# A change to a kernel

A Trainium2 kernel in raw Bass for eight cores. Each change is traced through the code before it is run; then its result is given, and at the end why.

## The inputs

From the reference program:

~~~python
D_MODEL = 1024
BATCH = 4
SEQ = 4096
DEPTH = 1
N_Q_HEADS = 8
N_KV_HEADS = 2
HEAD_DIM = 64
ATTN_WIDTH = N_Q_HEADS * HEAD_DIM
KV_WIDTH = N_KV_HEADS * HEAD_DIM
WINDOW = 128
BLOCK = 128
ROPE_DIM = HEAD_DIM // 4
ROPE_THETA = 500000.0
SSM_WIDTH = D_MODEL // 2
SSM_GROUP = 16
N_SSM_GROUPS = SSM_WIDTH // SSM_GROUP
SSM_STATE = 64
N_DIRS = 2
DT_MIN = 1e-3
DT_MAX = 1e-1
MIX_WIDTH = ATTN_WIDTH + SSM_WIDTH
IN_WIDTH = ATTN_WIDTH + 2 * KV_WIDTH + SSM_WIDTH
D_FF = 2816
CONV_WIDTH = 3
EPS = 1e-6
F32 = jnp.float32
def setup_inputs(seed: int = 0) -> dict:
    key = jax.random.key(seed)
    ks = jax.random.split(key, 24)
    G, P, C = N_SSM_GROUPS, SSM_STATE, SSM_GROUP
    nrm = lambda k, shape: jax.random.normal(k, shape, dtype=F32)
    x = nrm(ks[0], (BATCH, SEQ, D_MODEL))
    norm_mix_g = 1.0 + 0.02 * nrm(ks[1], (DEPTH, D_MODEL))
    w_in = nrm(ks[2], (DEPTH, D_MODEL, IN_WIDTH)) * D_MODEL ** -0.5
    n_idx = jnp.arange(P, dtype=F32)
    a_re = -0.5 + 0.01 * nrm(ks[3], (DEPTH, N_DIRS, G, P))
    a_im = math.pi * n_idx + 0.01 * nrm(ks[4], (DEPTH, N_DIRS, G, P))
    log_step = jax.random.uniform(ks[5], (DEPTH, N_DIRS, G), dtype=F32,
                                  minval=math.log(DT_MIN), maxval=math.log(DT_MAX))
    b_re = nrm(ks[6], (DEPTH, N_DIRS, G, P, C)) * (2.0 * C) ** -0.5
    b_im = nrm(ks[7], (DEPTH, N_DIRS, G, P, C)) * (2.0 * C) ** -0.5
    c_re = nrm(ks[8], (DEPTH, N_DIRS, G, C, P)) * P ** -0.5
    c_im = nrm(ks[9], (DEPTH, N_DIRS, G, C, P)) * P ** -0.5
    d_skip = 0.5 * nrm(ks[10], (DEPTH, G, C))
    w_glu = nrm(ks[11], (DEPTH, SSM_WIDTH, SSM_WIDTH)) * SSM_WIDTH ** -0.5
    sink = 0.5 * nrm(ks[12], (DEPTH, N_Q_HEADS))
    norm_attn_g = 1.0 + 0.02 * nrm(ks[13], (DEPTH, ATTN_WIDTH))
    norm_ssm_g = 1.0 + 0.02 * nrm(ks[14], (DEPTH, SSM_WIDTH))
    w_out = nrm(ks[15], (DEPTH, MIX_WIDTH, D_MODEL)) * MIX_WIDTH ** -0.5
    norm_ffn_g = 1.0 + 0.02 * nrm(ks[16], (DEPTH, D_MODEL))
    w_up = nrm(ks[17], (DEPTH, D_MODEL, 2 * D_FF)) * D_MODEL ** -0.5
    conv_w = nrm(ks[18], (DEPTH, CONV_WIDTH, 2 * D_FF)) * CONV_WIDTH ** -0.5
    conv_b = 0.02 * nrm(ks[19], (DEPTH, 2 * D_FF))
    w_down = nrm(ks[20], (DEPTH, D_FF, D_MODEL)) * D_FF ** -0.5
    norm_final_g = 1.0 + 0.02 * nrm(ks[21], (D_MODEL,))
    return {"x": x, "norm_mix_g": norm_mix_g, "w_in": w_in, "a_re": a_re, "a_im": a_im,
            "log_step": log_step, "b_re": b_re, "b_im": b_im, "c_re": c_re, "c_im": c_im,
            "d_skip": d_skip, "w_glu": w_glu, "sink": sink, "norm_attn_g": norm_attn_g,
            "norm_ssm_g": norm_ssm_g, "w_out": w_out, "norm_ffn_g": norm_ffn_g, "w_up": w_up,
            "conv_w": conv_w, "conv_b": conv_b, "w_down": w_down, "norm_final_g": norm_final_g}
~~~

## The kernel

This version passes the check below. Parts that the changes do not touch are left out, as marked.

~~~python
import contextlib
import numpy as np
import concourse.bass as bass
import concourse.mybir as mybir
from concourse.bass_utils import run_bass_kernel_spmd
F32 = mybir.dt.float32
BF16 = mybir.dt.bfloat16
I32 = mybir.dt.int32
ALU = mybir.AluOpType
AF = mybir.ActivationFunctionType
ADD, SUB, MUL, MIN, MAX = ALU.add, ALU.subtract, ALU.mult, ALU.min, ALU.max
D = 1024
# ... lines 13 to 17 left out
NQKV_G = 5
# ... lines 19 to 39 left out
class Area:
    def __init__(self, nc, lo_kb, hi_kb):
        self.nc, self.cur = nc, SB_BASE + int(lo_kb * 1024)
        self.hi = min(SB_END, SB_BASE + int(hi_kb * 1024))
    def alloc(self, name, shape, dt):
        nbytes = int(np.prod(shape[1:])) * (2 if dt == BF16 else 4)
        nbytes = (nbytes + 63) // 64 * 64
        assert self.cur + nbytes <= self.hi, (name, shape, self.cur, nbytes, self.hi)
        t = self.nc.alloc_sbuf_tensor_at(name, list(shape), dt, offset=self.cur)
        self.cur += nbytes
        return t
    def pair(self, name, shape, dt, n=2):
        return [self.alloc(f"{name}{i}", shape, dt) for i in range(n)]
# ... lines 53 to 59 left out
        before, self.emptied[i] = self.emptied[i], emptied_by
# ... lines 61 to 63 left out
def build_once(known):
# ... lines 65 to 70 left out
    win_d = din("w_in", [D, 1280])
    gains_d = din("gains", [1, 3584])
    gcol_d = din("gcol", [128, 12])
# ... lines 74 to 101 left out
    def semaphore(name):
        return stack.enter_context(nc.semaphore(name))
    pe_done, dve_done, act_done, pool_done = (semaphore(n) for n in ("pe_done", "dve_done", "act_done", "pool_done"))
# ... lines 105 to 115 left out
    def dve_at(*key):
        return ev.at("dve", key)
    def act_at(*key):
        return ev.at("act", key)
    def pool_at(*key):
        return ev.at("pool", key)
    fixed = Area(nc, 0, 5.5)
# ... lines 123 to 135 left out
    gcol = fixed.alloc("gcol", [128, 12], F32)
    nst = fixed.alloc("nst", [128, 3, 32], F32)
    stat = fixed.alloc("stat", [128, 128], F32)
    bbar = Area(nc, 5.5, 9.5).alloc("bbar", [128, 2, 512], F32)
    g_fin = Area(nc, 5.5, 9.5).alloc("g_fin", [128, D], F32)
    ncraw = Area(nc, 9.5, 13.5).alloc("ncraw", [128, 2, 512], F32)
    wglu_bf = Area(nc, 9.5, 13.5).alloc("wglu_bf", [128, 4, 512], BF16)
    braw = Area(nc, 13.5, 17.5).alloc("braw", [128, 2, 512], F32)
    g_ffn = Area(nc, 13.5, 17.5).alloc("g_ffn", [128, D], F32)
    g_att = Area(nc, 17.5, 19.5).alloc("g_att", [128, 512], F32)
    ysJ = Area(nc, 53.5, 87.5).alloc("ysJ", [128, 4, 8, NO], F32)
    uJ = Area(nc, 55.5, 87.5).alloc("uJ", [128, 4, 8, NA], BF16)
    prm_area = Area(nc, 196.25, 207.8)
    prm = prm_area.alloc("prm", [128, 21, 32], F32)
    (P_ARE, P_AIM, P_DT, P_ER, P_TH, P_C, P_S, P_LR, P_LI, P_T0, P_T1, P_T2, P_CR, P_CI, P_R16, P_T3,
     P_T4, P_T5, P_T6, P_T7, P_F16) = range(21)
    pri = prm_area.alloc("pri", [128, 32], I32)
    PW = prm_area.alloc("PW", [128, 2, 32, 17], F32)
    sidx = prm_area.alloc("sidx", [128, 256], F32)
    Cbf = prm_area.alloc("Cbf", [128, 2, 32, 16], BF16)
    def P(i):
# ... lines 157 to 163 stand in the diff
    cosT = pj.pair("cosT", [128, 512], F32)
    sinT = pj.pair("sinT", [128, 512], F32)
    rta = pj.alloc("rta", [128, 512], F32)
    rtb = pj.alloc("rtb", [128, 512], F32)
    qst = pj.pair("qst", [128, 4, 512], BF16)
    kst = pj.pair("kst", [128, 512], BF16)
    vst = [Area(nc, lo, lo + 2).alloc(f"vst{i}", [128, 4, 130], BF16) for i, lo in enumerate((17.5, 51.5))]
    ma = Area(nc, 19.5, 51.5)
    Mc = ma.pair("Mc", [128, 2, 4, 2, 16, 16], BF16, 4)
    sc = Area(nc, 87.5, 180.25)
    Wc = sc.pair("Wc", [128, 2, 4, 2, 16, 16], BF16) + Area(nc, 19.5, 35.5).pair("Wc2_", [128, 2, 4, 2, 16, 16], BF16)
    Ub = sc.pair("Ub", [128, 8, 512], BF16)
    WB = sc.pair("WB", [128, 4, 2, 2, 128], BF16)
    Tt = sc.pair("Tt", [128, 3, 8, 8, 16], BF16)
    Fb = sc.alloc("Fb", [128, 2, 8, 16], BF16)
    cosC = [sc.alloc("cosC0", [128, 4, NC16], F32), sc.alloc("cosC1", [128, 4, 256], F32)]
    sinC = [sc.alloc("sinC0", [128, 4, NC16], F32), sc.alloc("sinC1", [128, 4, 256], F32)]
# ... lines 181 to 189 stand in the diff
    Ew = sc.alloc("Ew", [128, 352], BF16)
    skips = sc.alloc("skips", [128, 32, 16], F32)
    dskc = sc.alloc("dskc", [128, 32], F32)
    qkv = Area(nc, 19.5, 35.5)
    kT = qkv.alloc("kT", [128, T_RP], BF16)
    vaug = qkv.alloc("vaug", [128, 18, 2, 65], BF16)
    qT = Area(nc, 35.5, 53.5).alloc("qT", [128, 4, T_EXT], BF16)
    h2T = Area(nc, 173.5, 207.8).alloc("h2T", [128, 8, T_EXT + 2], BF16)
    wout_bf = Area(nc, 87.5, 103.5).alloc("wout_bf", [128, 8, D], BF16)
    wst_ssm = Area(nc, 173.5, 190).alloc("wst_ssm", [128, 4, D], F32)
    mx = Area(nc, 103.5, 110)
    attn = mx.pair("attn", [128, 512], F32)
    mixT = mx.pair("mixT", [128, 4, 128], BF16)
    mx = Area(nc, 110, 173.5)
    ysgb = mx.alloc("ysgb", [128, 4, 8, NO], BF16)
    ys2 = mx.alloc("ys2", [128, 4, T_EXT], BF16)
    sig = mx.pair("sig", [128, 512], F32, 4)
    sqs = mx.alloc("sqs", [128, 4, 512], F32)
    PT = [mx.pair(f"PT{h}_", [128, 2, 512], BF16, 3) for h in range(2)]
    rden = mx.pair("rden", [128, 8], F32)
    bst = mx.alloc("bst", [128, 8, 17], F32)
    B_RS, B_HLS, B_SQA, B_LNA, B_RSA, B_SQF, B_LNF, B_RSF = range(8)
    mx = Area(nc, 53.5, 87.5)
    xc = mx.pair("xc", [128, D], F32, 3)
    x1 = mx.pair("x1t", [128, D], F32, 3)
    h2b = mx.pair("h2b", [128, D], BF16)
    mixed = mx.pair("mixed", [128, 512], BF16)
    actT = Area(nc, 21.5, 110).alloc("actT", [128, NPAIR, T_OWN], BF16)
    ff = Area(nc, 110, 173.5)
    wub = ff.pair("wub", [128, 8, 256], BF16, 4)
# ... lines 220 to 222 left out
    cv = [ff.pair(f"cv{i}_", [128, TW], F32) for i in range(NC)]
    NPRE = 18
    wdn = ff.pair("wdn", [128, D], BF16, NPRE)
    fd = Area(nc, 173.5, 207.8)
    wdn += fd.pair("wdnl", [128, D], BF16, NPAIR - NPRE)
    x1r = fd.pair("x1r", [128, D], F32)
    x2 = fd.pair("x2", [128, D], F32)
    yo = fd.pair("yo", [128, D], F32)
    jk = fd.alloc("jk", [128, D], BF16)
    wide = nc.alloc_psum_tensor("wide", [128, 6, 512], F32)
    psf = Banks([wide[:, i, :] for i in range(6)])
    bu_ps = [wide[:, 2 * i:2 * i + 2, :].rearrange("p b (q n) -> p (b q) n", n=256) for i in range(2)]
    pst = Banks([wide[:, i, :] for i in (4, 5)])
    ps_s = Banks([wide[:, 2 * i:2 * i + 2, :] for i in range(2)])
    psq = Banks([wide[:, i, :] for i in (4, 5)])
    psb = Banks([nc.alloc_psum_tensor(f"psb{i}", [128, 1024], BF16) for i in range(2)])
    place = {}
    const_in = semaphore("const_in")
    mask_in = semaphore("mask_in")
    u_out = semaphore("u_out")
    U_in = [semaphore(f"U_in{i}") for i in range(2)]
    Yg_out = [semaphore(f"Yg_out{i}") for i in range(NYG)]
    ys_in = semaphore("ys_in")
    w_late = semaphore("w_late")
# ... lines 247 to 253 stand in the diff
    k_out = [semaphore(f"k_out{i}") for i in range(2)]
    v_out = [semaphore(f"v_out{i}") for i in range(2)]
    qkv_in = semaphore("qkv_in")
    xc_in = [semaphore(f"xc_in{i}") for i in range(3)]
    wst_late = semaphore("wst_late")
    g_late = semaphore("g_late")
    x1_out = [semaphore(f"x1_out{i}") for i in range(3)]
    wub_in = [semaphore(f"wub_in{i}") for i in range(4)]
    wdn_in = semaphore("wdn_in")
    wdn_late = semaphore("wdn_late")
    x1r_in = [semaphore(f"x1r_in{i}") for i in range(2)]
    y_out = [semaphore(f"y_out{i}") for i in range(2)]
    N_Q_OUT = [3, 2]
    def qkv_tiles(g):
# ... lines 268 to 270 left out
    def tensor_program(pe):
# ... lines 272 to 289 left out
        def rotated(g, c):
# ... lines 291 to 294 left out
            pe.wait_ge(act_done, act_at("q", g, c))
# ... lines 296 to 298 left out
        for g in range(8):
            hT = hTs[g % 2]
            nn = qkv_tiles(g) * 128 if g < NQKV_G else 0
            if g:
                pe.wait_ge(act_done, act_at("hT", g, 0 if g <= NQKV_G else 2))
                pe.wait_ge(dve_done, dve_at("hT", g, 1 if g <= NQKV_G else 3))
            if nn:
                for c in (0, 4):
                    pf = place["q", g, c] = f_bank("dve", "rta", g, c)
                    for k in range(8):
                        if g == 0 and c == 0:
                            if k == 0:
                                pe.wait_ge(act_done, act_at("hT", 0, 2))
                                pe.wait_ge(dve_done, dve_at("hT", 0, 3))
                            if k % 2:
                                pe.wait_ge(dve_done, dve_at("w_in", k))
                            else:
                                pe.wait_ge(act_done, act_at("w_in", k))
                        ins = pe.matmul(pf[:, 0:nn], w_in_bf[:, k, c * 128:(c + 1) * 128], hT[:, k, 0:nn],
                                        start=(k == 0), stop=(k == 7))
                    ins.then_inc(pe_done, pe_up("q", g, c))
            for c in range(4):
                pf = place["u", g, c] = f_bank("act", "u", g, c)
                for k in range(8):
                    ins = pe.matmul(pf[:], w_in_bf[:, k, 768 + c * 128:896 + c * 128], hT[:, k, :], start=(k == 0),
# ... lines 324 to 329 left out
            if nn:
                for c in (1, 2, 3):
                    pf = place["q", g, c] = f_bank("act", "q", g, c)
                    for k in range(8):
                        ins = pe.matmul(pf[:, 0:nn], w_in_bf[:, k, c * 128:(c + 1) * 128], hT[:, k, 0:nn],
# ... lines 335 to 338 left out
                for j in range(qkv_tiles(g)):
                    pf = place["v", g, j] = f_bank("act", "v", g, j)
                    for k in range(8):
                        ins = pe.matmul(pf[:, 0:128], hT[:, k, j * 128:(j + 1) * 128], w_in_bf[:, k, 640:768],
# ... lines 343 to 354 left out
        def turned_weights(c):
            M = Mc[c]
            for d in range(2):
                pe.wait_ge(dve_done, dve_at("M", c, d))
                for hf in range(2):
                    pb = place["wb", c, d, hf] = b_bank("act", "wb", c, d, hf)
                    for i in range(8):
                        q, ri, sub = 2 * hf + i // 4, i // 2 % 2, i % 2
                        ins = pe.transpose(pb[:, i * 128:(i + 1) * 128], flat(M[:, d, q, ri, 8 * sub:8 * sub + 8, :]), ident[:])
                    ins.then_inc(pe_done, pe_up("wb", c, d, hf))
        def within(c):
            M, W = Mc[c], Wc[c]
            if c == 0:
                pe.wait_ge(act_done, act_at("Cbf", 1))
                pe.wait_ge(dve_done, dve_at("skips"))
            for e in range(2):
# ... lines 371 to 373 left out
                for q in range(4):
                    G = 4 * c + q
                    for ri in range(2):
                        pe.matmul(f4[:, 0, q, :], flat(M[rows, 0, q, ri, 8:16, :]), Cbf[rows, ri, G, :], start=(ri == 0),
                                  stop=(ri == 1), tile_position=at, skip_group_check=True)
                    for ri in range(2):
                        pe.matmul(f4[:, 1, q, :], flat(M[rows, 1, q, ri, 0:8, :]), Cbf[rows, ri, 16 + G, :], start=(ri == 0),
                                  stop=False, tile_position=at, skip_group_check=True)
                    for ri in range(2):
                        pe.matmul(f4[0:16, 1, q, :], M[rows, 0, q, ri, 15, :], Cbf[rows, ri, G, :], start=False,
# ... lines 384 to 387 left out
            for d in range(2):
                pe.wait_ge(dve_done, dve_at("Wc", c, d))
                near, far = (slice(8, 16), slice(0, 8)) if d == 0 else (slice(0, 8), slice(8, 16))
                for e in range(2):
                    rows, at = slice(64 * e, 64 * e + 64), (64 * e, 0)
                    pt = place["T1", c, d, e] = s_bank("act", "T1", c, d, e)
                    for q in range(4):
                        for ri in range(2):
                            ins = pe.matmul(pt[:, q * 128:(q + 1) * 128], flat(M[rows, d, q, ri, near, :]),
                                            flat(W[rows, d, q, ri, far, :]), start=(ri == 0), stop=(ri == 1), tile_position=at,
                                            skip_group_check=True)
                    ins.then_inc(pe_done, pe_up("T1", c, d, e))
            pe.wait_ge(act_done, act_at("F", c, 1))
# ... lines 401 to 411 left out
        def chunk_inputs(c, d):
            n = NC16 if d == 0 else 256
            pe.wait_ge(act_done, act_at("wb", c, d, 1))
            if d == 0:
                pe.wait_ge(U_in[c % 2], 128 * (c // 2 + 1))
            for ri in range(2):
                if c or d:
                    pe.wait_ge(dve_done, dve_at("mm", *((c, 0) if d else (c - 1, 1)), 3))
                for q in range(4):
                    for sub in range(2):
                        for e in range(2):
                            ins = pe.matmul(bu_ps[ri][64 * e:64 * e + 64, q, 0:n], WB[d][:, q, ri, sub, 64 * e:64 * e + 64],
                                            Ub[c % 2][:, 2 * q + e, sub:2 * n:2], start=(sub == 0), stop=(sub == 1),
                                            tile_position=(0, 64 * e), skip_group_check=True)
                ins.then_inc(pe_done, pe_up("bu", c, d, ri))
        def outputs(c):
            pe.wait_ge(dve_done, dve_at("P", c, 1))
            pe.wait_ge(act_done, act_at("T0", c, 1))
            U, T, W = Ub[c % 2], Tt[c % 2], Wc[c]
            for g in range(8):
# ... lines 432 to 434 left out
                          U[:, g, 0:NO].rearrange("p (n s) -> p s n", s=2), start=True, stop=False, skip_group_check=True)
                pe.matmul(py[:, NC16:NO], flat(T[:, 1, g, :, :]), U[:, g, 0:NO:2], start=False, stop=False,
                          skip_group_check=True)
                pe.matmul(py[:, 0:NC16], flat(T[:, 2, g, :, :]), U[:, g, 1:NO:2], start=False, stop=False,
                          skip_group_check=True)
                for d in range(2):
                    for sub in range(2):
                        for ri in range(2):
                            for k in range(2):
                                ins = pe.matmul(py[:, NC16 * sub:NC16 * sub + NC16], flat(W[rows, d, q, ri, 8 * sub:8 * sub + 8, :]),
                                                Pr[d][rows, 2 * ri + k, q, :], start=False,
                                                stop=(d == 1 and ri == 1 and k == 1), tile_position=at, skip_group_check=True)
                ins.then_inc(pe_done, pe_up("y", c, g))
        pe.wait_ge(act_done, act_at("u", 7, 3))
# ... lines 449 to 464 stand in the diff
            tile, before = psq.take(emptied_by)
            if before:
                pe.wait_ge(engine_done[before[0]], ev.at(before[0], before[1:]))
            return tile
        def two_banks(*emptied_by):
            tile, before = ps_s.take(emptied_by)
            if before:
                pe.wait_ge(engine_done[before[0]], ev.at(before[0], before[1:]))
            return tile
        def scores(n, kb):
            if n == 0 and kb == 0:
                pe.wait_ge(qkv_in, 16 * 21)
            if kb >= 0:
                pf = place["s", n, kb] = two_banks("act", "p", n, kb)
# ... lines 479 to 483 left out
        def values(n):
            blocks = [kb for kb in (n - 1, n, n + 1) if kb >= 0]
            pe.wait_ge(act_done, act_at("p", n, n))
# ... lines 487 to 505 left out
        def squares_summed(t):
            pe.wait_ge(act_done, act_at("sqs", t, 3))
# ... lines 508 to 520 left out
        def mixed_out(n, hf):
# ... lines 522 to 525 left out
            for k in (4, 5, 6, 7, 0, 1, 2, 3):
                if k == 0 and hf == 0:
                    pe.wait_ge(act_done, act_at("mixT", n))
# ... lines 529 to 562 left out
        pe.wait_ge(act_done, act_at("h2T", 16))
# ... lines 564 to 587 left out
    def vector_program(v):
# ... lines 589 to 595 left out
        def after(*key):
            v.wait_ge(dve_done, dve_at(*key))
        def settled():
            v.wait_ge(dve_done, ev.count["dve"])
        def tt(out, a, b, op, *key):
            v.tensor_tensor(out=out, in0=a, in1=b, op=op).then_inc(dve_done, dve_up(*key))
        def ts(out, a, s1, s2, op0, op1, *key):
            v.tensor_scalar(out=out, in0=a, scalar1=s1, scalar2=s2, op0=op0, op1=op1).then_inc(dve_done, dve_up(*key))
# ... lines 604 to 606 left out
        ts(angb[:], angb[:], ifr[:, 0:1], None, MUL, ALU.bypass, "an")
        after("an")
        v.tensor_copy(out=angi[:], in_=angb[:]).then_inc(dve_done, dve_up("an_i"))
        after("an_i")
        tt(angb[:], angb[:], angi[:], SUB, "an_r")
        v.wait_ge(act_done, act_at("dt"))
# ... lines 613 to 617 left out
        ts(P(P_T1), P(P_TH), 1.0 / TWO_PI, None, MUL, ALU.bypass, "turns")
# ... lines 619 to 623 left out
        stt(P(P_T1), P(P_T2), -TWO_PI, P(P_TH), MUL, ADD, "ang")
        settled()
        ts(P(P_T1), P(P_T1), PI, -PI, MIN, MAX, "ang2")
# ... lines 627 to 631 left out
        tt(P(P_T4), P(P_T4), P(P_T5), ADD, "lam2")
# ... lines 633 to 635 left out
        ts(P(P_T4), P(P_TH), 16.0 / TWO_PI, None, MUL, ALU.bypass, "f16")
# ... lines 637 to 641 left out
        tt(P(P_F16), P(P_T4), P(P_T5), SUB, "F16")
        v.wait_ge(act_done, act_at("an_h"))
        tt(angs[1][:], angs[1][:], angs[1][:], MUL, "an_h2")
        after("an_h2")
        ts(cosT[0][:], angs[1][:, 0:512], -2.0, 1.0, MUL, ADD, "cosT", 0)
        ts(step[:, 1:2], angs[1][:, 512:513], -2.0, 1.0, MUL, ADD, "step_c")
        v.tensor_copy(out=step[:, 0:1], in_=angs[0][:, 512:513]).then_inc(dve_done, dve_up("step_s"))
        ts(step[:, 2:3], angs[0][:, 512:513], -1.0, None, MUL, ALU.bypass, "step_n")
        v.tensor_copy(out=sinT[0][:], in_=angs[0][:, 0:512]).then_inc(dve_done, dve_up("sinT", 0))
        v.wait_ge(act_done, act_at("half_sin"))
# ... lines 652 to 654 left out
        ts(P(P_C), P(P_T2), -2.0, 1.0, MUL, ADD, "cos")
        settled()
        tt(P(P_LR), P(P_ER), P(P_C), MUL, "lr")
        settled()
        tt(P(P_LI), P(P_ER), P(P_S), MUL, "li")
# ... lines 660 to 668 left out
        ts(P(P_T0), P(P_LR), -1.0, None, ADD, ALU.bypass, "lr1")
# ... lines 670 to 674 left out
        tt(P(P_T1), P(P_T1), P(P_T2), ADD, "c3")
# ... lines 676 to 682 left out
        tt(P(P_T1), P(P_T1), P(P_T2), SUB, "c6")
# ... lines 684 to 691 left out
        for k in (1, 2, 4, 8):
            ar, ai = PW[:, 0, :, 1:k + 1], PW[:, 1, :, 1:k + 1]
            br, bi = (PW[:, ri, :, k:k + 1].to_broadcast([128, 32, k]) for ri in range(2))
            s0, s1, s2, s3 = (t[:, 0:32 * k].rearrange("p (q k) -> p q k", k=k) for t in pwt)
            settled()
            tt(s0, ar, br, MUL, "pw_a", k)
            tt(s1, ai, bi, MUL, "pw_b", k)
            tt(s2, ar, bi, MUL, "pw_c", k)
            tt(s3, ai, br, MUL, "pw_d", k)
            settled()
            tt(PW[:, 0, :, k + 1:2 * k + 1], s0, s1, SUB, "pw_r", k)
            tt(PW[:, 1, :, k + 1:2 * k + 1], s2, s3, ADD, "pw", 2 * k)
        def qkc(ap, ax):
            return ap.unsqueeze(ax).to_broadcast([128, 4, 16, 16])
        def power(ri, d, c, lo, up):
            ap = PW[:, ri, 16 * d + 4 * c:16 * d + 4 * c + 4, lo:lo + 16]
            return qkc(ap if up else ap[:, :, ::-1], 3)
        def coeff(t, ri, d, c):
# ... lines 710 to 728 stand in the diff
                if c >= 2:
                    v.wait_ge(pe_done, pe_at("T1", c - 2, 1, 1))
                lr, li = power(0, d, c, 1, d == 0), power(1, d, c, 1, d == 0)
                nr, ni = coeff(ncraw, 0, d, c), coeff(ncraw, 1, d, c)
                settled()
                tt(mk[0], ni, li, MUL, "W_a", c, d)
                tt(mk[1], nr, lr, MUL, "W_b", c, d)
                tt(mk[2], nr, li, MUL, "W_c", c, d)
                tt(mk[3], ni, lr, MUL, "W_d", c, d)
                after("W_b", c, d)
                tt(W[:, d, :, 0, :, :], mk[0], mk[1], SUB, "W_r", c, d)
                after("W_d", c, d)
                tt(W[:, d, :, 1, :, :], mk[2], mk[3], ADD, "Wc", c, d)
        def norm_group(g):
            gs = slice(4 * g, 4 * g + 4)
            v.wait_ge(act_done, act_at("rms", g))
            v.reciprocal(out=nst[:, 2, gs], in_=nst[:, 1, gs]).then_inc(dve_done, dve_up("rstd", g))
            after("rstd", g)
            for j in range(4):
                if g:
                    v.wait_ge(pe_done, pe_at("tr", g - 1, j))
                ts(hbs[j][:], xts[j][:], nst[:, 2, 4 * g + j:4 * g + j + 1], None, MUL, ALU.bypass, "hb", g, j)
        def odd_transposed(g, j):
            v.wait_ge(pe_done, pe_at("tr", g, j))
            if g >= 2:
                v.wait_ge(pe_done, pe_at(*(("v", g - 2, qkv_tiles(g - 2) - 1) if g - 2 < NQKV_G else ("u", g - 2, 3))))
            v.tensor_copy(out=hTs[g % 2][:, :, j * 128:(j + 1) * 128],
                          in_=place["tr", g, j][:].rearrange("p (k t) -> p k t", k=8)).then_inc(dve_done, dve_up("hT", g, j))
        def next_tables(g):
            cs, sn, ct, st = cosT[g % 2], sinT[g % 2], cosT[1 - g % 2], sinT[1 - g % 2]
            after("rot", g, 4)
            ts(ct[:], cs[:], step[:, 1:2], None, MUL, ALU.bypass, "ct", g)
            ts(st[:], sn[:], step[:, 1:2], None, MUL, ALU.bypass, "st", g)
            after("ct", g)
            stt(ct[:], sn[:], step[:, 2:3], ct[:], MUL, ADD, "cosT", g + 1)
            after("st", g)
            stt(st[:], cs[:], step[:, 0:1], st[:], MUL, ADD, "sinT", g + 1)
        def rotated(g, c):
            n, rows = qkv_tiles(g) * 128, slice(0, 128 if c == 0 else 32)
            out = qst[g % 2][rows, 0, 0:n] if c == 0 else kst[g % 2][rows, 0:n]
            v.wait_ge(act_done, act_at("q", g, c))
            if c == 0:
                after("sinT", g)
                if g:
                    after("rot", g - 1, 4)
            else:
                after("rot", g, 0)
            tt(rta[rows, 0:n], place["q", g, c][rows, 0:n], cosT[g % 2][rows, 0:n], MUL, "rta", g, c)
            v.wait_ge(pe_done, pe_at("r", g, c))
            tt(rtb[rows, 0:n], place["r", g, c][rows, 0:n], sinT[g % 2][rows, 0:n], MUL, "rtb", g, c)
            after("rtb", g, c)
            tt(out, rta[rows, 0:n], rtb[rows, 0:n], ADD, "rot", g, c)
        norm_group(0)
# ... lines 782 to 789 stand in the diff
            return ap.rearrange("p (a c) -> p a c", c=16)
        def bc(ap):
            return ap.unsqueeze(2).to_broadcast([128, 32, 16])
        t0, t1, t2, t3 = (v3(m[:].rearrange("p q n -> p (q n)")[:, 0:512]) for m in mm)
        tt(t0, v3(braw[:, 0, :]), bc(P(P_CR)), MUL, "bb_a")
        tt(t1, v3(braw[:, 1, :]), bc(P(P_CI)), MUL, "bb_b")
        tt(t2, v3(braw[:, 1, :]), bc(P(P_CR)), MUL, "bb_c")
        tt(t3, v3(braw[:, 0, :]), bc(P(P_CI)), MUL, "bb_d")
        after("bb_d")
        tt(v3(bbar[:, 0, :]), t0, t1, SUB, "bb_r")
        tt(v3(bbar[:, 1, :]), t2, t3, ADD, "bbar")
        for g in range(8):
            if g < 7:
                norm_group(g + 1)
# ... lines 804 to 816 stand in the diff
            if d == 0:
                br, bi = bu_ps[0][:, :, 0:n], bu_ps[1][:, :, 0:n]
            else:
                br, bi = bu_ps[0][:, :, ::-1], bu_ps[1][:, :, ::-1]
            m = [t[:, :, 0:n] for t in mm]
            v.wait_ge(act_done, act_at("tab", c, d))
            v.wait_ge(pe_done, pe_at("bu", c, d, 0))
            settled()
            tt(m[0], br, cs[:], MUL, "mm", c, d, 0)
            tt(m[3], br, sn[:], MUL, "mm", c, d, 1)
            v.wait_ge(pe_done, pe_at("bu", c, d, 1))
            tt(m[1], bi, sn[:], MUL, "mm", c, d, 2)
            tt(m[2], bi, cs[:], MUL, "mm", c, d, 3)
            after("mm", c, d, 2)
            tt(m[0], m[0], m[1], ADD, "wr", c, d)
            after("mm", c, d, 3)
            tt(m[2], m[2], m[3], SUB, "wi", c, d)
            for ri in range(2):
                after("wr" if ri == 0 else "wi", c, d)
                for q in range(4):
                    rho = prm[:, P_R16, 16 * d + 4 * c + q:16 * d + 4 * c + q + 1].to_broadcast([128, n])
                    v.tensor_tensor_scan(out=mm[2 * ri + 1][:, q, 0:n], data0=rho, data1=mm[2 * ri][:, q, 0:n], initial=0.0,
                                         op0=MUL, op1=ADD).then_inc(dve_done, dve_up("z", c, d, ri, q))
# ... lines 840 to 851 left out
            tt(to[2], zi, cs, MUL, "P2", c, d)
            stt(to[1], zi, -1.0, sn, MUL, MUL, "P", c, d)
        for i in range(2):
            v.wait_ge(q_out[i], 16 * N_Q_OUT[i])
            v.wait_ge(k_out[i], 16 * N_Q_OUT[i])
            v.wait_ge(v_out[i], 16 * N_Q_OUT[i])
        v.wait_ge(pe_done, pe_at("u", 7, 3))
        v.wait_ge(act_done, act_at("u", 7, 3))
        v.memset(Pr[0][:, :, :, 0:1], 0.0).then_inc(dve_done, dve_up("Pr0"))
        v.memset(skips[:], 0.0).then_inc(dve_done, dve_up("skips0"))
        v.memset(Ew[:], 0.0).then_inc(dve_done, dve_up("Ew0"))
        after("Ew0")
        v.tensor_copy(out=Ew[:, 112:240], in_=ident[:]).then_inc(dve_done, dve_up("Ew"))
        v.wait_ge(b_in, 96)
        for e in range(2):
# ... lines 867 to 876 stand in the diff
        def masked(n):
            for kb in (n - 1, n + 1):
                if kb >= 0:
                    m = msk[:, 0:128] if kb == n - 1 else msk[:, 128:256]
                    pt = PT[n % 2][kb - n + 1][:].rearrange("p g (j t) -> p (g j) t", j=4)
                    v.wait_ge(act_done, act_at("p", n, kb))
                    tt(pt, pt, m.unsqueeze(1).to_broadcast([128, 8, 128]), MUL, "p", n, kb)
        def attended(n):
            h = n % 2
            for g in range(2):
                o3 = place["o", n, g][:, 0:260].rearrange("p (j d) -> p j d", j=4)
                rd = rden[h][:, 4 * g:4 * g + 4]
                v.wait_ge(pe_done, pe_at("o", n, g))
                tt(rd, o3[:, :, 64], esink[:, 4 * g:4 * g + 4], ADD, "den", n, g)
# ... lines 891 to 900 left out
        def attn_mixed(n):
            h = n % 2
            v.wait_ge(act_done, act_at("rsa", n))
            stt(mixed[h][:], attn[h][:], bst[:, B_RSA, n:n + 1], g_att[:], MUL, MUL, "mixa", n)
        def gated(t):
            w = min(64, NO - 64 * t)
            for co in range(4):
                v.wait_ge(act_done, act_at("sig", t, co))
# ... lines 909 to 911 left out
        def residual(n):
# ... lines 913 to 917 left out
            for hf in range(2):
                v.wait_ge(pe_done, pe_at("x1", n, hf))
                cols = slice(hf * 512, (hf + 1) * 512)
                stt(x1[i][:, cols], place["x1", n, hf][:], bst[:, B_RS, n:n + 1], xc[i][:, cols], MUL, ADD, "x1", n, hf)
        def normed_residual(n):
            v.wait_ge(act_done, act_at("rsf", n))
# ... lines 924 to 929 left out
        for t in range(5):
            gated(t)
            if t == 1:
                v.wait_ge(wst_late, 16)
                for k in range(4):
                    ts(wout_bf[:, 4 + k, :], wst_ssm[:, k, :], gcol[:, k:k + 1], None, MUL, ALU.bypass, "wout", k)
# ... lines 936 to 946 left out
        for p in range(NPAIR):
            for t in range(NT):
                n = min(TW, T_OWN - t * TW)
                i = (p * NT + t) % NC
                for gv in range(2):
                    ch = gv * NPAIR + p
                    c, pf = cv[i][gv], place["up", p, t, gv]
                    v.wait_ge(act_done, act_at("tap1", p, t, gv))
                    stt(c[:, 0:n], pf[:, 0:n], cw[:, ch:ch + 1], c[:, 0:n], MUL, ADD, "tap0", p, t, gv)
                    after("tap0", p, t, gv)
                    stt(c[:, 0:n], pf[:, 2:n + 2], cw[:, 88 + ch:89 + ch], c[:, 0:n], MUL, ADD, "tap2", p, t, gv)
        def sums(n):
            h = n % 2
            v.wait_ge(x1r_in[h], 16 * (n // 2 + 1))
            if n >= 2:
                v.wait_ge(act_done, act_at("sqo", n - 2))
            for hf in range(2):
# ... lines 964 to 967 left out
                tt(x2[h][:, cols], place["dn", n, hf][:], x1r[h][:, cols], ADD, "x2", n, hf)
        def normed_sums(n):
            h = n % 2
            s = stat4(28 + n % 4)
            v.wait_ge(act_done, act_at("sqo", n))
            ts(s[:, 1:2], s[:, 0:1], 1.0 / D, EPS, MUL, ADD, "mso", n)
            v.wait_ge(act_done, act_at("rmso", n))
# ... lines 975 to 985 left out
    def scalar_program(a):
        def after(*key):
            a.wait_ge(act_done, act_at(*key))
        def act(out, in_, func, *key, **how):
            a.activation(out=out, in_=in_, func=func, **how).then_inc(act_done, act_up(*key))
# ... lines 991 to 997 left out
        act(angs[0][:], angb[:], AF.Sin, "an_s", scale=6.283185)
        act(angs[1][:], angb[:], AF.Sin, "an_h", scale=3.141592)
        a.wait_ge(dve_done, dve_at("ang2"))
        act(P(P_S), P(P_T1), AF.Sin, "sin")
        act(P(P_T2), P(P_T1), AF.Sin, "half_sin", scale=0.5)
        def squares(g):
# ... lines 1004 to 1009 left out
            act(nst[:, 1, 4 * g:4 * g + 4], nst[:, 0, 4 * g:4 * g + 4], AF.Sqrt, "rms", g, scale=1.0 / D, bias=epsc[:, 0:1])
        def even_transposed(g, j):
            a.wait_ge(pe_done, pe_at("tr", g, j))
            if g >= 2:
                a.wait_ge(pe_done, pe_at(*(("v", g - 2, qkv_tiles(g - 2) - 1) if g - 2 < NQKV_G else ("u", g - 2, 3))))
            act(hTs[g % 2][:, :, j * 128:(j + 1) * 128], place["tr", g, j][:].rearrange("p (k t) -> p k t", k=8), AF.Copy,
                "hT", g, j)
        def stored(g, c):
            nn = qkv_tiles(g) * 128
            if g >= 2 and c == 0:
                a.wait_ge(q_out[g % 2], 16 * (g // 2))
                a.wait_ge(k_out[g % 2], 16 * (g // 2))
            a.wait_ge(pe_done, pe_at("q", g, c))
            act(qst[g % 2][:, c, 0:nn] if c < 4 else kst[g % 2][:, 0:nn], place["q", g, c][:, 0:nn], AF.Copy, "q", g, c)
        squares(0)
# ... lines 1025 to 1032 stand in the diff
                stored(g, 0)
                stored(g, 4)
            for c in range(4):
                a.wait_ge(pe_done, pe_at("u", g, c))
                act(uJ[:, c, :, g * 64:(g + 1) * 64], place["u", g, c][:].rearrange("p (n j) -> p j n", j=8), AF.Copy,
                    "u", g, c)
                if g >= NQKV_G and g < 7 and c in (0, 2):
                    even_transposed(g + 1, c)
            if g < NQKV_G:
                stored(g, 1)
                even_transposed(g + 1, 2)
                stored(g, 2)
                stored(g, 3)
                even_transposed(g + 1, 0)
                if g == 0:
# ... lines 1048 to 1050 left out
                for j in range(qkv_tiles(g)):
                    a.wait_ge(pe_done, pe_at("v", g, j))
                    act(vst[g % 2][:, j, :].rearrange("p (g d) -> p g d", g=2)[:, :, 0:64],
                        place["v", g, j][:, 0:128].rearrange("p (g d) -> p g d", g=2), AF.Copy, "v", g, j)
            if g < 6:
                squares(g + 2)
        def turns(c, d):
# ... lines 1058 to 1060 left out
            for q in range(4):
                at = 16 * d + 4 * c + q
                act(ang[:, q, 0:n], sidx[:, 0:n], AF.Copy, "turns_a", c, d, q, scale=prm[:, P_F16, at:at + 1])
            after("turns_a", c, d, 3)
            act(angn[:, :, 0:n], ang[:, :, 0:n], AF.Copy, "turns_i", c, d)
            after("turns_i", c, d)
            act(angf[:, :, 0:n], angn[:, :, 0:n], AF.Copy, "turns", c, d)
        def table(c, d):
# ... lines 1069 to 1072 left out
            act(sinC[d][:], ang[:, :, 0:n], AF.Sin, "tab_s", c, d, scale=6.283185)
            act(cosC[d][:], ang[:, :, 0:n], AF.Sin, "tab_h", c, d, scale=3.141592)
# ... lines 1075 to 1077 left out
            act(cosC[d][:], cosC[d][:], AF.Identity, "tab", c, d, scale=-2.0, bias=onec[:, 0:1])
        def to_states(c, d):
            if c:
                a.wait_ge(pe_done, pe_at("bu", c - 1, d, 1))
            for hf in range(2):
                a.wait_ge(pe_done, pe_at("wb", c, d, hf))
                act(WB[d][:, 2 * hf:2 * hf + 2, :, :, :].rearrange("p q r s x -> p (q r s x)"), place["wb", c, d, hf][:], AF.Copy,
                    "wb", c, d, hf)
        def within(c):
            if c:
                a.wait_ge(pe_done, pe_at("T0", c - 1, 1))
            for e in range(2):
                a.wait_ge(pe_done, pe_at("F", c, e))
                act(Fb[:, :, e:8:2, :], place["F", c, e][:, 0:128].rearrange("p (w g x) -> p w g x", w=2, g=4), AF.Copy,
# ... lines 1092 to 1095 left out
            for d in range(2):
                for e in range(2):
                    a.wait_ge(pe_done, pe_at("T1", c, d, e))
                    act(T[:, 1 + d, e:8:2, :, :].rearrange("p g i x -> p g (i x)"),
                        place["T1", c, d, e][:].rearrange("p (g x) -> p g x", g=4), AF.Copy, "T1", c, d, e)
            for hf in range(2):
                a.wait_ge(pe_done, pe_at("T0", c, hf))
                act(T[:, 0, :, 4 * hf:4 * hf + 4, :].rearrange("p g i x -> p i g x"),
                    place["T0", c, hf][:].rearrange("p (i g x) -> p i g x", i=4, g=8), AF.Copy, "T0", c, hf)
# ... lines 1105 to 1110 left out
        act(Cbf[:, 0, :, :].rearrange("p q c -> p (q c)"), ncraw[:, 0, :], AF.Copy, "Cbf", 0, scale=-1.0)
        act(Cbf[:, 1, :, :].rearrange("p q c -> p (q c)"), ncraw[:, 1, :], AF.Copy, "Cbf", 1)
# ... lines 1113 to 1115 left out
        to_states(0, 0)
        to_states(0, 1)
        within(0)
        table(0, 1)
        for c in range(4):
            if c < 3:
                turns(c + 1, 0)
                to_states(c + 1, 0)
                table(c + 1, 0)
                turns(c + 1, 1)
                to_states(c + 1, 1)
# ... lines 1127 to 1136 left out
        def weights(n, kb):
            if kb >= 0:
# ... lines 1139 to 1141 left out
                act(PT[n % 2][kb - n + 1][:], place["s", n, kb], AF.Exp, "p", n, kb, scale=0.125)
        def power_of(out, in_, key, n, scale, bias=None):
            act(bst[:, out - 1, n:n + 1], in_, AF.Ln, key, "ln", n, scale=scale, bias=epsc[:, 0:1])
            after(key, "ln", n)
            if bias is None:
                act(bst[:, out, n:n + 1], bst[:, out - 1, n:n + 1], AF.Exp, key, n, scale=-0.5)
            else:
                act(bst[:, out, n:n + 1], bst[:, out - 1, n:n + 1], AF.Exp, key, n, scale=-0.5, bias=bias)
# ... lines 1150 to 1163 left out
        def mixed_transposed(n):
# ... lines 1165 to 1167 left out
            act(mixT[n % 2][:], place["mT", n][:, 0:512].rearrange("p (k t) -> p k t", k=4), AF.Copy, "mixT", n)
# ... lines 1169 to 1178 left out
        def normed_transposed(n):
# ... lines 1180 to 1182 left out
            act(h2T[:, :, n * 128 + 2:n * 128 + 130], place["h2", n][:].rearrange("p (k t) -> p k t", k=8), AF.Copy, "h2T", n)
# ... lines 1184 to 1191 left out
        act(bst[:, B_LNA, :], place["ssq"], AF.Ln, "ln_s", scale=1.0 / 512, bias=epsc[:, 0:1])
        after("ln_s")
        act(bst[:, B_HLS, :], bst[:, B_LNA, :], AF.Copy, "hls", scale=0.5)
        act(bst[:, B_RS, :], bst[:, B_LNA, :], AF.Exp, "rs", scale=-0.5)
# ... lines 1196 to 1215 left out
        for p in range(NPAIR):
            for t in range(NT):
# ... lines 1218 to 1221 left out
                for gv in range(2):
                    ch = gv * NPAIR + p
                    a.wait_ge(pe_done, pe_at("up", p, t, gv))
                    act(cv[k % NC][gv][:, 0:n], place["up", p, t, gv][:, 1:n + 1], AF.Identity, "tap1", p, t, gv,
                        scale=cw[:, 44 + ch:45 + ch], bias=cb[:, ch:ch + 1])
# ... lines 1227 to 1238 left out
    def gpsimd_program(g):
        for i in range(2):
            g.memset(vst[i][:], 1.0).then_inc(pool_done, pool_up("vst", i))
        for gr in range(NQKV_G):
# ... lines 1243 to 1247 left out
            g.wait_ge(act_done, act_at("v", gr, n - 1))
# ... lines 1249 to 1257 left out
        def fraction(c, d):
            n = NC16 if d == 0 else 256
            g.wait_ge(act_done, act_at("turns", c, d))
            g.tensor_tensor(out=ang[:, :, 0:n], in0=ang[:, :, 0:n], in1=angf[:, :, 0:n], op=SUB).then_inc(
# ... lines 1262 to 1274 left out
        g.wait_ge(act_done, act_at("Cbf", 1))
# ... lines 1276 to 1296 left out
        g.wait_ge(act_done, act_at("rsf", 16))
# ... lines 1298 to 1300 left out
        for p in range(NPAIR):
            for t in range(NT):
# ... lines 1303 to 1310 left out
                g.wait_ge(act_done, act_at("silu", p, t))
# ... lines 1312 to 1317 left out
    def sync_program(s):
        s.dma_start(out=angb[:], in_=pos_d.partition_broadcast(128)).then_inc(pos_in, 16)
        for out, src in ((ident_f, ident_d), (rmat_f, rmat_d), (ifr, ifr_d), (cw, cw_d), (cb, cb_d), (gcol, gcol_d)):
            s.dma_start(out=out[:], in_=src[:, :]).then_inc(const_in, 16)
        s.dma_start(out=esink[:], in_=sink_d.partition_broadcast(128)).then_inc(const_in, 16)
        s.dma_start(out=msk_f[:], in_=msk_d[:, :]).then_inc(mask_in, 16)
        s.dma_start(out=P(P_ARE), in_=are_d[:, :]).then_inc(param_in, 16)
        s.dma_start(out=P(P_AIM), in_=aim_d[:, :]).then_inc(param_in, 16)
        s.dma_start(out=P(P_DT), in_=ls_d[:, :]).then_inc(param_in, 16)
        s.dma_start(out=sidx[:], in_=sidx_d.partition_broadcast(128)).then_inc(param_in, 16)
        def load_x(gr):
            for j in range(4):
                t = gr * 4 + j
                if gr:
                    s.wait_ge(dve_done, dve_at("hb", gr - 1, j))
# ... lines 1333 to 1344 stand in the diff
        s.dma_start(out=ncraw[:, 1, :], in_=cim_d[:, :]).then_inc(b_in, 16)
        for gr in range(1, 8):
            load_x(gr)
        def store_u(g0, g1):
            s.wait_ge(act_done, act_at("u", g1 - 1, 3))
            for c in range(4):
                s.dma_start(out=us_d[c * 128:(c + 1) * 128, :, 64 * g0:64 * g1], in_=uJ[:, c, :, 64 * g0:64 * g1]).then_inc(
                    u_out, 16)
        def load_u(c):
            for j in range(8):
                s.dma_start(out=Ub[c % 2][16 * j:16 * j + 16, :, :],
                            in_=us_d[c * 128:(c + 1) * 128, j, :].rearrange("(g c) n -> c g n", c=16)).then_inc(U_in[c % 2], 16)
        store_u(0, 5)
        for i in range(2):
            s.wait_ge(q_out[i], 16 * N_Q_OUT[i])
# ... lines 1360 to 1373 left out
        for c in range(4):
            if c == 1:
                s.wait_ge(dve_done, dve_at("bbar"))
                s.dma_start(out=g_ffn[:], in_=gains_d[:, G_FFN:G_FFN + D].partition_broadcast(128)).then_inc(gains_in, 16)
                s.dma_start(out=g_att[:], in_=gains_d[:, G_ATT:G_ATT + 512].partition_broadcast(128)).then_inc(gains_in, 16)
            if c == 3:
# ... lines 1380 to 1388 left out
                s.wait_ge(dve_done, dve_at("M", 3, 1))
                s.dma_start(out=g_fin[:], in_=gains_d[:, G_FIN:G_FIN + D].partition_broadcast(128)).then_inc(g_late, 16)
            for g in range(8):
                s.wait_ge(act_done, act_at("gelu", c, g))
# ... lines 1393 to 1402 left out
        s.wait_ge(act_done, act_at("gelu", 3, 7))
# ... lines 1404 to 1450 left out
def _prep_inputs(inp, dbg=False):
    f = lambda a: np.ascontiguousarray(np.asarray(a, dtype=np.float32))
    x = f(inp["x"])
    w_in = f(inp["w_in"][0])
    heads = np.arange(640).reshape(10, 64)
    qk = np.concatenate([heads[:8, :16].ravel(), heads[:8, 16:].ravel(), heads[8:, :16].ravel(), heads[8:, 16:].ravel()])
    w_in_r = np.ascontiguousarray(np.concatenate([w_in[:, qk], w_in[:, 640:]], axis=1))
# ... lines 1458 to 1465 left out
    shared = dict(
        w_in=w_in_r, gains=np.ascontiguousarray(gains),
        gcol=np.ascontiguousarray(np.concatenate([f(inp["norm_ssm_g"][0]).reshape(4, 128),
# ... lines 1469 to 1514 left out
~~~

## The check

Each version is built for the chip and then run in the instruction-level simulator with its race detector on. The run must end, and the outputs must be finite and agree with the reference within bounds. A version can fail by a data race, a semaphore race, a deadlock, NaN or inf, wrong values, a read of memory that it has not written, or a refusal by the build. The simulator fills memory that was never written with NaN and refuses most reads of bytes that still belong to an earlier tile.

## Change 1, to the kernel above

~~~diff
--- before.py
+++ after.py
@@ -157,7 +157,7 @@
         return prm[:, i, :]
     pj = Area(nc, 87.5, 180.25)
     w_in_bf = pj.alloc("w_in_bf", [128, 8, 1280], BF16)
-    wst = pj.pair("wst", [128, 1280], F32)
+    wst = pj.pair("wst", [128, 1280], F32) + Area(nc, 180.25, 190.25).pair("wst_", [128, 1280], F32)
     xts = pj.pair("xt", [128, D], F32, 4)
     hbs = pj.pair("hb", [128, D], BF16, 4)
     hTs = pj.pair("hT", [128, 8, 512], BF16)
@@ -181,9 +181,10 @@
     ang = sc.alloc("ang", [128, 4, 256], F32)
     angn = sc.alloc("angn", [128, 4, 256], I32)
     angf = angn[:].bitcast(F32)
-    angb = Area(nc, 180.25, 188).alloc("angb", [128, 513], F32)
-    angi = Area(nc, 184.25, 190).alloc("angi", [128, 513], I32)
-    angs = Area(nc, 188.25, 196).pair("angs", [128, 513], F32)
+    an_area = Area(nc, 35.5, 51.5)
+    angb = an_area.alloc("angb", [128, 513], F32)
+    angi = an_area.alloc("angi", [128, 513], I32)
+    angs = an_area.pair("angs", [128, 513], F32)
     mm = Area(nc, 180.25, 196.25).pair("mm", [128, 4, 256], F32, 4)
     Pr = sc.pair("Pr", [128, 4, 4, NC16], BF16)
     Yg = sc.pair("Yg", [128, NO], F32, NYG)
@@ -247,7 +248,7 @@
     gains_in = semaphore("gains_in")
     param_in = semaphore("param_in")
     b_in = semaphore("b_in")
-    wst_in = [semaphore(f"wst_in{i}") for i in range(2)]
+    wst_in = [semaphore(f"wst_in{i}") for i in range(4)]
     pos_in = semaphore("pos_in")
     xt_in = [semaphore(f"xt_in{i}") for i in range(4)]
     q_out = [semaphore(f"q_out{i}") for i in range(2)]
@@ -449,16 +450,16 @@
         pe.wait_ge(dve_done, dve_at("rtb", 4, 4))
         turned_weights(0)
         chunk_inputs(0, 0)
+        chunk_inputs(0, 1)
         within(0)
-        chunk_inputs(0, 1)
         for c in range(4):
             if c < 3:
                 turned_weights(c + 1)
                 chunk_inputs(c + 1, 0)
             outputs(c)
             if c < 3:
+                chunk_inputs(c + 1, 1)
                 within(c + 1)
-                chunk_inputs(c + 1, 1)
         ps_s.left([("dve", "mm", 3, 1, 3)] * 2)
         psq.left([("act", "gelu", 3, 6), ("act", "gelu", 3, 7)])
         def q_bank(*emptied_by):
@@ -710,19 +711,15 @@
             at = 256 * d + 64 * c
             return qkc(t[:, ri, at:at + 64].rearrange("p (q c) -> p q c", c=16), 2)
         mk = [m[:].rearrange("p q (k c) -> p q k c", c=16) for m in mm]
-        def to_states(c, d):
-            M = Mc[c]
+        def to_states(c, d, ri):
             lr, li = power(0, d, c, 0, d == 1), power(1, d, c, 0, d == 1)
-            br, bi = coeff(bbar, 0, d, c), coeff(bbar, 1, d, c)
+            br, bi = coeff(bbar, ri, d, c), coeff(bbar, 1 - ri, d, c)
+            ta, tb = mk[2 * ri], mk[2 * ri + 1]
             settled()
-            tt(mk[0], lr, br, MUL, "M_a", c, d)
-            tt(mk[1], li, bi, MUL, "M_b", c, d)
-            tt(mk[2], lr, bi, MUL, "M_c", c, d)
-            tt(mk[3], li, br, MUL, "M_d", c, d)
-            after("M_b", c, d)
-            tt(M[:, d, :, 0, :, :], mk[0], mk[1], SUB, "M_r", c, d)
-            after("M_d", c, d)
-            tt(M[:, d, :, 1, :, :], mk[2], mk[3], ADD, "M", c, d)
+            tt(ta, lr, br, MUL, "M_a", c, d, ri)
+            tt(tb, li, bi, MUL, "M_b", c, d, ri)
+            after("M_b", c, d, ri)
+            tt(Mc[c][:, d, :, ri, :, :], ta, tb, ADD if ri else SUB, *(("M", c, d) if ri else ("M_r", c, d)))
         def from_states(c):
             for d in range(2):
                 W = Wc[c]
@@ -782,8 +779,8 @@
         odd_transposed(0, 1)
         odd_transposed(0, 3)
         for kc in (1, 3, 5, 7):
-            v.wait_ge(wst_in[1], 16 * (kc // 2 + 1))
-            ts(w_in_bf[:, kc, :], wst[1][:], gcol[:, 4 + kc:5 + kc], None, MUL, ALU.bypass, "w_in", kc)
+            v.wait_ge(wst_in[kc % 4], 16 * (kc // 4 + 1))
+            ts(w_in_bf[:, kc, :], wst[kc % 4][:], gcol[:, 4 + kc:5 + kc], None, MUL, ALU.bypass, "w_in", kc)
         v.wait_ge(b_in, 64)
         ts(ncraw[:], ncraw[:], -1.0, None, MUL, ALU.bypass, "ncraw")
         def v3(ap):
@@ -804,13 +801,13 @@
             if g < NQKV_G:
                 rotated(g, 0)
                 rotated(g, 4)
+            to_states(g // 2, g % 2, 0)
+            if g < 7:
+                for j in (3, 1) if g < NQKV_G else (1, 3):
+                    odd_transposed(g + 1, j)
             if g + 1 < NQKV_G:
                 next_tables(g)
-            to_states(g // 2, g % 2)
-            if g < 7:
-                odd = (3, 1) if g < NQKV_G else (1, 3)
-                for j in odd:
-                    odd_transposed(g + 1, j)
+            to_states(g // 2, g % 2, 1)
         def chunk_scan(c, d):
             n = NC16 if d == 0 else 256
             cs, sn = cosC[d], sinC[d]
@@ -867,10 +864,9 @@
             rows = slice(64 * e, 64 * e + 16)
             tt(skips[rows, :, :], ident_f[rows, rows].unsqueeze(1).to_broadcast([16, 32, 16]),
                dskc[rows, :].unsqueeze(2).to_broadcast([16, 32, 16]), MUL, *(("skips",) if e else ("skips", 0)))
+        from_states(0)
         for c in range(4):
             chunk_scan(c, 0)
-            if c == 0:
-                from_states(0)
             chunk_scan(c, 1)
             if c < 3:
                 from_states(c + 1)
@@ -1025,8 +1021,8 @@
         even_transposed(0, 0)
         even_transposed(0, 2)
         for kc in (0, 2, 4, 6):
-            a.wait_ge(wst_in[0], 16 * (kc // 2 + 1))
-            act(w_in_bf[:, kc, :], wst[0][:], AF.Copy, "w_in", kc, scale=gcol[:, 4 + kc:5 + kc])
+            a.wait_ge(wst_in[kc % 4], 16 * (kc // 4 + 1))
+            act(w_in_bf[:, kc, :], wst[kc % 4][:], AF.Copy, "w_in", kc, scale=gcol[:, 4 + kc:5 + kc])
         squares(1)
         for g in range(8):
             if g < NQKV_G:
@@ -1333,12 +1329,12 @@
                 s.dma_start(out=xts[j][:], in_=x_d[t * 128:(t + 1) * 128, :]).then_inc(xt_in[j], 16)
         load_x(0)
         for kc in range(8):
-            if kc >= 2:
+            if kc >= 4:
                 if kc % 2:
-                    s.wait_ge(dve_done, dve_at("w_in", kc - 2))
+                    s.wait_ge(dve_done, dve_at("w_in", kc - 4))
                 else:
-                    s.wait_ge(act_done, act_at("w_in", kc - 2))
-            s.dma_start(out=wst[kc % 2][:], in_=win_d[kc * 128:(kc + 1) * 128, :]).then_inc(wst_in[kc % 2], 16)
+                    s.wait_ge(act_done, act_at("w_in", kc - 4))
+            s.dma_start(out=wst[kc % 4][:], in_=win_d[kc * 128:(kc + 1) * 128, :]).then_inc(wst_in[kc % 4], 16)
         s.dma_start(out=braw[:, 0, :], in_=bre_d[:, :]).then_inc(b_in, 16)
         s.dma_start(out=braw[:, 1, :], in_=bim_d[:, :]).then_inc(b_in, 16)
         s.dma_start(out=ncraw[:, 0, :], in_=cre_d[:, :]).then_inc(b_in, 16)
~~~

### Trace

1. The diff in order.
- `wst` grows from two to four slots. `wst[2]` and `wst[3]` lie at 180.25 to 190.25 KiB.
- `angb`, `angi` and `angs` move from 180.25–196 to an area at 35.5–51.5 KiB.
- `wst_in` becomes four semaphores.
- PE: `chunk_inputs(0, 1)` and `chunk_inputs(c + 1, 1)` move ahead of `within`.
- DVE `to_states` is split by `ri`, each half using two of the four `mk` tiles.
- The DVE and ACT `w_in` loops index `wst[kc % 4]` and wait `wst_in[kc % 4]`.
- DVE group loop: the first `to_states` half precedes the odd transposes, then `next_tables`, then the second half.
- DVE: `from_states(0)` moves ahead of `chunk_scan(0, 0)`.
- SP: the reuse wait becomes `kc - 4`, and DMAs target `wst[kc % 4]`.

2. Space of the new slots. Each is 1280 × 4 = 5120 bytes, a multiple of 64. Two take 10240 bytes, and 190.25 − 180.25 KiB is 10240 bytes, so the assert holds with equality. The four angle tiles round 2052 up to 2112 bytes, 8448 in all, inside 16 KiB. Both fit.

3. Who shares 35.5–51.5? `Mc` holds four tiles of 4096 bf16 = 8 KiB from 19.5, so `Mc[2]` starts at 35.5 and covers 35.5–43.5. The angle tiles end near 43.75 and so touch `Mc[2]` and the start of `Mc[3]`. `Mc[2]` is first written by DVE in `to_states(2, 0, 0)` at g = 4. DVE has by then passed `v.wait_ge(act_done, act_at("an_h"))`, the last ACT access of these tiles, and its own reads of `angs` (`sinT` 0, `step_s`) come long before in the queue, with `after`/`settled` waits between. `qT` and the second `Wc` pair come later still. This move closes.

4. Staging semaphores. SP for kc = 0..3 issues without waits. kc = 4 waits ACT `w_in` 0, kc = 5 waits DVE `w_in` 1, kc = 6 waits ACT `w_in` 2, kc = 7 waits DVE `w_in` 3. ACT waits `wst_in[0]` ≥ 16 (kc 0), `wst_in[2]` ≥ 16 (kc 2), `wst_in[0]` ≥ 32 (kc 4), `wst_in[2]` ≥ 32 (kc 6). DVE does the same on semaphores 1 and 3. The second DMA on each semaphore is issued only after the consumer of the first has completed, so no two in-flight DMAs share one. The Trainium skill's DMA page asks for one semaphore per in-flight slot, and that is kept. No semaphore race and no slot overwrite among the `wst` uses.

5. Who else uses 180.25–190.25? `mm = Area(nc, 180.25, 196.25).pair("mm", [128, 4, 256], F32, 4)` gives 4 KiB each: `mm[0]` 180.25–184.25, `mm[1]` 184.25–188.25, `mm[2]` 188.25–192.25, `mm[3]` 192.25–196.25. `wst[2]` is 180.25–185.25 and `wst[3]` is 185.25–190.25. Question: is the first write of `mm` ordered after the last read of `wst[2]`?

6. The first printed writes of `mm` are the `bb` products on DVE: t0..t3 take the first 512 floats (2 KiB) of each tile. `tt(t0, ..., "bb_a")` writes 180.25–182.25, wholly inside `wst[2]`. `bb_b` writes 184.25–186.25, over the end of `wst[2]` and the start of `wst[3]`. `bb_c` writes 188.25–190.25, inside `wst[3]`.
The last reader of `wst[2]` is ACT: `act(w_in_bf[:, 6, :], wst[2][:], AF.Copy, "w_in", 6, ...)`. The last writer is the DMA for kc = 6.
DVE's waits after `norm_group(0)` and before `bb_a`, in order: those of `odd_transposed(0, 1)` and `(0, 3)`, `wst_in[1]` and `wst_in[3]` up to 32, then `v.wait_ge(b_in, 64)`. None is `act_at("w_in", 6)`, and none is `wst_in[2]`.

7. Does some chain supply the order indirectly?
- Through `b_in`: the four `b_in` DMAs are issued by SP after the kc = 7 DMA. SP has by then waited ACT `w_in` 2 and DVE `w_in` 3, and nothing about kc = 6's consumption.
- Through `wst_in[3]` ≥ 32: that is the DMA of kc = 7, whose SP wait is DVE `w_in` 3.
- Through ACT: the last ACT event that DVE has waited for is at most one before its `w_in` loop, such as `rms` 0. ACT `w_in` 6 comes after its `squares(0)`, `even_transposed(0, 0)` and `(0, 2)`. The first DVE wait on a later ACT event is `rms` 1 in `norm_group(1)`, which comes after the `bb` block.
- Through PE: `pe_at("tr", 0, j)` concerns transposes of the first group, which need `hb`, not `w_in`.
No printed path orders ACT `w_in` 6 before `bb_a`. The lines from `norm_group(0)` through the `bb` block are all printed, so no omitted wait can sit between.

8. The old layout had these bytes under the angle tiles, whose ACT accesses were closed by the `an_h` wait. The old `wst` pair lay in `pj`, away from `mm`. The hazard is therefore introduced by the placement. For `wst[3]` the reader is DVE itself, earlier in the same strict FIFO queue, and DVE waited for its DMA; its own read for kc = 7 has no wait before `bb_b`.
The power loop's `pwt` buffers are defined in left-out lines; if they share `mm`, a further conflict with the early DMAs would follow, but this is not needed.

9. PE reorder. `chunk_inputs(0, 1)` waits ACT `wb` (0, 1, 1), which ACT issues before its `within(0)`, and DVE `mm` (0, 0, 3), which needs `bu` (0, 0) from the PE call just before. ACT `table(0, 1)` follows ACT `within(0)`; `chunk_scan(0, 1)` needs it, while PE reaches `within(0)` without it. Middle trip c = 1: PE does `turned_weights(2)`, `chunk_inputs(2, 0)` after `mm` (1, 1, 3), `outputs(1)`, then `chunk_inputs(2, 1)` after `mm` (2, 0, 3). DVE reaches that after `from_states(2)`, which waits `T1` (0, 1, 1), long done. Last trip c = 3 only runs `outputs(3)`. No cycle appears in the printed lines. `bu_ps` uses banks 0–3 and `pst` banks 4–5, so no new bank sharing.

10. `from_states(0)` earlier: it writes `mk` (`mm`) and `Wc[0]` at 87.5–95.5, inside `w_in_bf`, whose last PE reader is covered by `pe_at("u", 7, 3)` earlier on DVE. It closes.

11. `to_states` split. `ri` = 0: `lr*br - li*bi`. `ri` = 1: br is row 1 and bi is row 0, giving `lr*bi + li*br`. Same values. `settled()` opens each half, and key `M` still marks the last write. `next_tables` still precedes the next group's `rotated`. Correct.

12. Weighing. One fault is found: DVE `bb_a` and `bb_b` write `mm[0]` and `mm[1]` over `wst[2]` with no order against ACT's read for kc = 6. ACT would probably have finished in time, because four further DMAs precede `b_in` 64, yet the detector looks for the ordering itself, and the printed code has none. Everything else but the overlap with `wst[3]` closes. The forecast is a reported data race in SBUF at 180.25–185.25 KiB.

Verdict before the run: it fails with a data race (chance of passing: 6 in 100).

### Result

The version failed with a data race.

~~~text
RaceCondition: Single-core race (core 0)
WRITE(mm0_125) without proper synchronization with prior op READ(wst_0_76) which is Activation instruction #18, but this WRITE is only synchronized with Activation instructions through #16.
Prior Instruction I-9420 : ACT Activation out=[dt.bfloat16@w_in_bf_73_set+7680:[[10240, 128], [1, 1280]]] in=[dt.float32@wst_0_76_set:[[1280, 128], [1, 1280]], 0, dt.float32@gcol_56_set+10:[[12, 128], [1, 1]], 0] func=ActivationFunctionType.Copy  update:S[act_done]++1
Current Instruction I-7082 : DVE TensorTensor out=[dt.float32@mm0_125_set:[[1024, 128], [1, 512]]] in=[dt.float32@braw_63_set:[[1024, 128], [1, 512]], dt.float32@prm_68_set+384:[[672, 128], [1, 32], [0, 16]]] op=AluOpType.mult  update:S[dve_done]++1
~~~

## Trying a fix

Steps 5 to 7 found this. `mm0_125` is `mm[0]`, written by `bb_a`; `wst_0_76` is `wst[2]`, and `gcol` offset 10 marks `w_in` 6, Activation #18, beyond the covered #16. The first `mm` write must wait for it. `wst[3]` deserves the same closure.

~~~diff
--- before.py
+++ after.py
@@ -784,4 +784,6 @@
         v.wait_ge(b_in, 64)
         ts(ncraw[:], ncraw[:], -1.0, None, MUL, ALU.bypass, "ncraw")
+        v.wait_ge(act_done, act_at("w_in", 6))
+        after("w_in", 7)
         def v3(ap):
             return ap.rearrange("p (a c) -> p a c", c=16)
~~~

ACT `w_in` 6 follows `wst_in[2]` reaching 32, so the new wait covers both its read and the DMA. `after("w_in", 7)` closes the overlap of `mm[1]` and `mm[2]` with `wst[3]`. No cycle arises: ACT needs only transposes fed by `norm_group(0)` and SP loads, all earlier. No space changes. The remaining risk is a race that the first one hid, in the reordered scan or in left-out users of the moved bytes. Chance of passing: 81 in 100.

The patched version passed the check.

The run confirms that the wait for ACT `w_in` 6 removes the reported race, and the check finds no other in the patched version; it was not run on a chip. The patch cures the fault; `after("w_in", 7)` was not tested alone. Given up is the overlap of the `bb` products with ACT's last Copies. "ACT needs only transposes" and loads is too narrow: `ang2`, and DVE `w_in` 1 through SP, are needed too, both earlier on DVE.

## Why change 1 failed

The rule that decides: a write by one engine over bytes that another engine reads needs a wait that orders it after that read. It is in the message and in the Trainium skill's page on the architecture. Before the change `wst` lay in `pj`, apart from `mm`.

A chip could be harmed too: the engines are independent. A late Copy could mix `bb_a` products with weights (not run).

The trace in hindsight. The forecast was right. Step 6 decided it: the `bb_a` range lies wholly inside `wst[2]`, and DVE has no wait for ACT `w_in` 6; step 7 ruled out the indirect paths and found SP's wait for ACT `w_in` 2, which likely is the "through #16".

Steps 6 and 7, which decide, hold for ACT's read of `wst[2]`. Step 3 names the second `Wc` pair among those that come later in 35.5–51.5, but that pair lies at 19.5–35.5 and does not touch the angle tiles; nothing turns on it. Step 8's remark on `pwt` rests on left-out lines; the patched version leaves `pwt` alone and passes, so no such conflict is reported. The doubts of steps 3, 9, 10 and 11 are settled for the simulator by the same pass. Step 8's remark on `wst[3]` is not tested separately, since the patched version adds `after("w_in", 7)`. That ACT "would probably have finished in time" is a guess; no run shows it.

To carry over. When a staging buffer gains slots in memory that another tile also uses, check that the other tile's first write is ordered, directly or through a chain of waits, after the last read of every new slot; of another engine's reads, a wait on a later DMA's semaphore only inherits what its issuer had waited for.
